# A change to a kernel

A Trainium2 kernel in raw Bass. Each change is traced through the code before it is run; then its result is given, and at the end why.

## The inputs

From the reference program:

~~~python
D_MODEL = 2048
BATCH = 1
SEQ = 256
DEPTH = 1
SSM_WIDTH = D_MODEL // 2
SSM_GROUP = 16
SSM_GROUPS = SSM_WIDTH // SSM_GROUP
SSM_STATE = 64
DT_MIN = 0.001
DT_MAX = 0.1
ATTN_HEADS = 8
HEAD_DIM = 128
ATTN_WIDTH = ATTN_HEADS * HEAD_DIM
MOBA_BLOCK = 256
MOBA_TOPK = 3
Q_BLOCK = 128
REL_BUCKETS = 32
REL_MAX_DIST = 128
D_FF = 4 * D_MODEL
N_MOD = 6
EPS = 1e-6
NEG_INF = -1e30
IN_WIDTH = SSM_WIDTH + 3 * ATTN_WIDTH + 2 * D_MODEL
NSA_WIDTH = D_MODEL // 2
NSA_HEADS = NSA_WIDTH // HEAD_DIM
NSA_KV_HEADS = max(1, NSA_HEADS // 4)
NSA_GROUP = NSA_HEADS // NSA_KV_HEADS
CMP_LEN = 32
CMP_STRIDE = 16
SLC_LEN = 64
N_SELECT = 16
FORCED_SCORE = 1e4
WINDOW = 512
WIN_BLOCK = 128
SLC_Q_CHUNK = 32
RNN_WIDTH = D_MODEL - NSA_WIDTH
RNN_BLOCKS = RNN_WIDTH // HEAD_DIM
RNN_BLOCK_DIM = RNN_WIDTH // RNN_BLOCKS
CONV_WIDTH = 4
LRU_C = 8.0
PEER_HEADS = 8
PEER_KEYS = 128
PEER_EXPERTS = PEER_KEYS * PEER_KEYS
PEER_TOPK = 16
PEER_DQ = 256
PEER_TOK_CHUNK = 128
ROPE_THETA = 10000.0
def setup_inputs(seed=0):
    out = dict(first_inputs(seed))
    for name, value in second_inputs(seed + 1).items():
        if name != "x":
            out[name + "_2"] = value
    return out
def setup_inputs(seed=0):
    import zlib
    import numpy as np
    out = dict(_drawn_inputs(seed))
    spreads = {}
    factors = {'rel_bias': 3.039,
     'norm_mix_g': 8.0,
     'ssm_a_re': 64.0,
     'ssm_a_im': 64.0,
     'ssm_log_dt': 64.0,
     'ssm_b_re': 64.0,
     'ssm_b_im': 64.0,
     'ssm_c_re': 64.0,
     'ssm_c_im': 64.0,
     'b_glu': 8.0,
     'norm_mlp_g': 5.101,
     'norm_mix_g_2': 6.627,
     'norm_ffn_g_2': 28.847,
     'q_norm_g_2': 8.0,
     'k_norm_g_2': 8.0,
     'cmp_pe_k_2': 185.983,
     'cmp_pe_v_2': 90.723,
     'gate_b_2': 6.156,
     'conv_b_2': 5.11,
     'lru_ba_2': 8.0,
     'lru_bi_2': 5.716,
     'out_g_attn_2': 58.659,
     'out_g_rnn_2': 67.644}
    for name, (base, spread) in spreads.items():
        noise = np.random.default_rng([zlib.crc32(name.encode()), seed]).standard_normal(out[name].shape)
        drawn = base * np.exp(spread * noise) if base else spread * noise
        out[name] = jnp.asarray(drawn.astype(out[name].dtype))
    for name, factor in factors.items():
        out[name] = (out[name] * factor).astype(out[name].dtype)
    return out
~~~

## The kernel

This version passes the check below. Parts that the changes do not touch are left out, as marked.

~~~python
from contextlib import ExitStack
import numpy as np
import concourse.bass as bass
from concourse import mybir
F32 = mybir.dt.float32
F32R = mybir.dt.float32r
I32 = mybir.dt.int32
U32 = mybir.dt.uint32
ALU = mybir.AluOpType
ACT = mybir.ActivationFunctionType
AX = mybir.AxisListType
P = 128
T = 256
D = 2048
DC = D // P
EPS = 1e-6
# ... lines 17 to 19 left out
    at = 0
# ... lines 21 to 33 left out
RAW, HI, AHEAD = 6, 4, 3
PAN = {}
def _panels():
    at = 0
# ... lines 38 to 42 left out
        PAN[name] = at
# ... lines 44 to 48 left out
def _heads():
    at = PAN["qkv"]
    for h in range(8):
# ... lines 52 to 56 left out
        if h == 0:
            first = at
# ... lines 59 to 64 left out
def _second():
    at = PAN["xr"]
    for first, n in ((0, 16), (34, 8), (32, 1), (66, 2), (33, 1), (68, 16), (58, 8), (42, 16), (16, 16)):
# ... lines 68 to 74 stand in the diff
class Chain:
    def __init__(self, engine, semaphore):
        self.engine, self.semaphore, self.n = engine, semaphore, 0
    def __call__(self, instruction, wait=True):
# ... lines 79 to 82 left out
    def wait(self):
        self.engine.wait_ge(self.semaphore, self.n)
GRP = {}
FREED = []
def _groups():
    at, count = 0, {"a": 0, "d": 0, "f": 0}
# ... lines 89 to 94 left out
        GRP[name] = at
# ... lines 96 to 99 left out
_groups()
def head_group(h):
    return GRP["head0"] if h == 0 else GRP["heads"] + 3 * (h - 1)
# ... lines 103 to 108 stand in the diff
def in2_panel(n):
    for name, first, count in (("xg", 29, 8), ("ksw", 21, 8), ("gl", 20, 1), ("q", 13, 7), ("q0", 12, 1), ("kv", 8, 4)):
        if n >= first:
# ... lines 112 to 117 left out
N2 = 32
PICKS = 128
# ... lines 120 to 143 left out
    before = [r for r in range(q) if PLACES[r] == PLACES[q]]
    return STEPS[before[-1]][:2] if before else None
PARTS = ((0, 0, 2), (0, 2, 5), (0, 5, 8), (1, 0, 2), (1, 2, 4), (1, 4, 6), (1, 6, 8))
# ... lines 147 to 167 left out
    at = 0
# ... lines 169 to 171 left out
    return at
CONSTS = _consts()
SEMS = """
# ... lines 175 to 181 stand in the diff
"""
def constants():
    out = np.zeros((P, CONSTS), np.float32)
    def put(name, value):
        at, n = CON[name]
# ... lines 187 to 201 left out
    add, mul = np.zeros((P, 2, 16), np.float32), np.zeros((P, 2, 16), np.float32)
# ... lines 203 to 221 left out
def build(nc, a):
    ctx = ExitStack()
    with ctx:
        def sb(name, shape, dt=F32):
            return ctx.enter_context(nc.sbuf_tensor(name, shape, dt))
# ... lines 227 to 229 left out
        ones = sb("ones", [P, P])
        mod = sb("mod", [P, 12 * DC])
        gain = sb("gain", [P, DC])
        rstd = sb("rstd", [P, 2, T])
        csil = sb("csil", [P, 2, DC])
        sg = sb("sg", [P, 4, T])
        mix = sb("mix", [P, 2, T])
        stat = sb("stat", [P, 5, 32])
        sp4 = sb("sp4", [P, 8])
        gate_t = sb("gate_t", [P, 2, 24])
        kcn = sb("kcn", [P, 32])
        kcn2 = sb("kcn2", [P, 32])
        kcr = sb("kcr", [P, 2, 32])
        vcx = sb("vcx", [P, 32])
        cs = sb("cs", [P, 3, 16])
        with ExitStack() as over:
            raws_r = over.enter_context(nc.sbuf_tensor("raws_r", [P, RAW, 8, P], F32R))
        w_lo = [raws_r[:, i, :, :] for i in range(RAW)]
# ... lines 248 to 255 left out
        w_hi = [sb(f"w_hi{i}", [P, 8, P], F32R) for i in range(HI)]
        opa_both = sb("opa_both", [P, DC, 2, T], F32R)
        opa_hi, opa_lo = opa_both[:, :, 0, :], opa_both[:, :, 1, :]
        acts = sb("acts", [P, 32, T])
        tmp = acts[:, 16:32, :]
        with ExitStack() as early:
            def es(name, shape, dt=F32):
                return early.enter_context(nc.sbuf_tensor(name, shape, dt))
# ... lines 264 to 268 left out
        idx_t = sb("idx_t", [P, 2 * PICKS], I32)
        with ExitStack() as over_b:
            wide_b = over_b.enter_context(nc.sbuf_tensor("wide_b", [P, 4, D], F32))
        opb_both = sb("opb_both", [P, DC, 2, T], F32R)
        opb_hi, opb_lo = opb_both[:, :, 0, :], opb_both[:, :, 1, :]
        def flat(ap):
            return ap.rearrange("p a t -> p (a t)")
# ... lines 276 to 278 left out
        c_x = flat(acts[:, 24:32, :]).rearrange("p (r g m) -> p r g m", r=2, g=32)
        ssm_flat = ssm_w[:, :, :, :, :].rearrange("p a b c t -> p (a b c t)")
        b_x = ssm_flat[:, 0:2048].rearrange("p (r g m) -> p r g m", r=2, g=32)
# ... lines 282 to 288 stand in the diff
        ab_tmp = a_raws[:, 2:4, :].rearrange("p r (g m) -> p r g m", g=32)
        ca_x = a_acc[:, 0:2, :].rearrange("p r (g m) -> p r g m", g=32)
        ab_t = a_acc[:, 2:4, :].rearrange("p r (j s) -> p r j s", j=8)
# ... lines 292 to 297 left out
        acc16 = a_acc[:, :, :].rearrange("p h (c t) -> p (h c) t", t=T)
        raw16 = a_raws[:, :, :].rearrange("p h (c t) -> p (h c) t", t=T)
        u_buf, r_buf = raw16[:, 0:8, :], raw16[:, 8:16, :]
        i_buf, q_buf = acts[:, 20:28, :], acc16[:, 5:13, :]
        def square_of(i):
# ... lines 303 to 313 stand in the diff
        score = flat(acts[:, 16:32, :]).rearrange("p (u k) -> p u k", u=32)
        p_acc = [flat(acts[:, 16 + 8 * c:24 + 8 * c, :]) for c in range(2)]
        top_v = flat(raw16[:, 0:2, :]).rearrange("p (u k) -> p u k", u=32)
        top_i = flat(raw16[:, 2:4, :]).rearrange("p (u k) -> p u k", u=32)
        top_u = top_i.bitcast(U32)
        top_f = flat(raw16[:, 4:6, :]).rearrange("p (u k) -> p u k", u=32)
# ... lines 320 to 328 left out
        ps = ctx.enter_context(nc.psum_tensor("ps", [P, 8, 512], F32))
        S = {n: ctx.enter_context(nc.semaphore("s_" + n)) for n in SEMS.split()}
# ... lines 331 to 333 left out
        def col(name, j=0, n=1):
            at = COL[name][0] + j
            return cols[:, at:at + n]
# ... lines 337 to 339 left out
        ident = cst("ident")
# ... lines 341 to 344 left out
        UNITS = 16
        mean2, rs2 = [mix[:, :, :], sg[:, 0:2, :]], [rstd[:, :, :], sg[:, 2:4, :]]
        def modcol(v, n=DC, j=0):
            return mod[:, v * DC + j:v * DC + j + n]
        def wait_freed(engine, group):
            name, count = FREED[group]
            engine.wait_ge(S[name], count)
# ... lines 352 to 413 left out
        def _(pe):
            def mm(out, lhs, rhs, start, stop):
                return nc.tensor.matmul(out, lhs, rhs, start=start, stop=stop)
# ... lines 417 to 441 left out
            def linear(p0, g0, rhs, groups=16, ready=None, beat=None, swapped=False, sums=None, between=None,
                       both=None):
                def half(j, x):
                    if both is not None:
                        wide_panel(halves(p0, j, swapped)[x], j % 4, both, 8 * x, x == 0, x == 1,
                                   ready if j == 0 else None)
                        return
                    panel(halves(p0, j, swapped)[x], ps[:, j % 4, 0:T], rhs, 8 * x, x == 0, x == 1,
                          ready if j == 0 else None)
                for j in range(groups):
                    if g0 + j >= 4:
                        wait_freed(pe, g0 + j - 4)
                    half(j, 0)
                    if not (swapped and j < 4):
                        half(j, 1)
                    elif j == 3:
                        for i in range(4):
                            half(i, 1)
                    if between:
                        between(j)
                    if beat is not None and (beat + j) % BEATS == 0:
                        ada_sums(2 + (beat + j) // BEATS)
                    if sums and (j >= 5 if swapped else j >= 2):
                        for k in range(4) if swapped and j == 5 else (j - 2,):
                            sums(k)
                if sums:
                    sums(groups - 2)
                    sums(groups - 1).then_inc(S["ss"], 1)
            def plain_sums(base):
                def add(k):
                    pe.wait_ge(S["sq"], base + k + 1)
                    return mm(ps[:, 6, 0:T], ones[:, :], tmp[:, k, :], k == 0, k == DC - 1)
                return add
# ... lines 475 to 556 left out
            def drive(j):
                if j:
                    pe.wait_ge(S["wdone"], j)
                for r in range(2):
                    for i in range(4):
                        rows = slice(32 * i, 32 * i + 32)
                        out = ps[:, 4 + i, r * N_CHUNK:(r + 1) * N_CHUNK]
                        mm(out, ab_t[rows, r, j, :], u_even[j][rows], True, False)
                        m = mm(out, b_t[rows, r, j, :], u_odd[j][rows], False, True)
                m.then_inc(S["vmm"], 1)
# ... lines 567 to 697 left out
            linear(PAN["out"], GRP["out"], opa, ready=("op", 16, 4), beat=0, swapped=True, sums=plain_sums(4),
                   both=opa_both)
            for q in range(4):
                linear(PAN["ff"] + 64 * q, GRP[f"ff1_{q}"], opa, ready=("op", 20, 2), beat=16 + 32 * q, swapped=q == 0,
                       both=opa_both)
# ... lines 703 to 706 left out
            def part(n, x):
# ... lines 708 to 724 left out
            def square_sums(i):
                pe.wait_ge(S["zsq"], i + 1)
                mm(ps[:, 4 + i % 2, :], ones[:, :], flat(square_of(i)), True, True).then_inc(S["zss"], 1)
            def swap_pair(k):
                pe.wait_ge(S["zy"], k + 1)
# ... lines 730 to 745 stand in the diff
            pe.wait_ge(S["uop"], 1)
            recurrent(0)
# ... lines 748 to 750 left out
            pe.wait_ge(S["lsig"], 16)
            mm(ps[:, 6, :], cst("swap"), flat(acts[:, 8:10, :]), True, True).then_inc(S["zsw"], 1)
# ... lines 753 to 766 left out
            pe.wait_ge(S["zmean"], 2)
            square_sums(3)
            pe.wait_ge(S["zrot"], 2)
            swap_pair(2)
            pe.wait_ge(S["blkd"], 1)
            pe.wait_ge(S["zmean"], 3)
            compress(0)
            pe.wait_ge(S["zrot"], 3)
            swap_pair(3)
# ... lines 776 to 791 stand in the diff
            for qc in range(2):
                m = nc.tensor.transpose(ps[:, 6, qc * P:(qc + 1) * P], acc16[:, 4, qc * P:(qc + 1) * P], ident)
# ... lines 794 to 800 left out
            pe.wait_ge(S["kcd"], 1)
            pe.wait_ge(S["vctc"], 1)
# ... lines 803 to 832 left out
            def attend(n):
# ... lines 834 to 839 left out
                if 5 <= n < N2 + 5:
# ... lines 841 to 851 left out
                    m.then_inc(S["pv"], 1)
            for i in range(12):
                part(31 + i // 2, i % 2)
                if i == 0:
                    pe.wait_ge(S["ptct"], 4)
# ... lines 857 to 870 stand in the diff
                for b in range(4):
                    for k in range(4):
# ... lines 873 to 875 left out
            for x in range(2):
                p = PAN["keys"] + x
                pe.wait_ge(S["lo"], p + 1)
                for c in range(2):
                    for b in range(8):
# ... lines 881 to 885 left out
                        hi, lo = opb_hi[:, hp, c * P:(c + 1) * P], opb_lo[:, hp, c * P:(c + 1) * P]
# ... lines 887 to 909 left out
        def _(act):
            link = Chain(act, S["chain_a"])
            split_n = [0]
            def split_to(limit):
                for p in range(split_n[0], min(limit, PANELS)):
                    act.wait_ge(land[p % RAW], 16 * (BEFORE + p // RAW + 1))
                    if p >= HI:
                        act.wait_ge(S["panel"], p - HI + 1)
                    nc.scalar.activation(w_hi[p % HI][:, :, :].rearrange("p b n -> p (b n)"), raw[p % RAW],
                                         ACT.Copy).then_inc(S["hi"], 1)
                    split_n[0] = p + 1
# ... lines 921 to 928 left out
            def keep_up(p0, n, swapped=False, square=None):
                for j in range(n):
                    split_to(halves(p0, j, swapped)[1] + 1 + AHEAD)
                    if square and j:
                        square(j - 1)
                if square:
                    square(n - 1)
            def square_row(group):
                def put(k):
                    wait_freed(act, group + k)
                    nc.scalar.activation(tmp[:, k, :], x_res[:, k, :], ACT.Square).then_inc(S["sq"], 1)
                return put
            def square_twice(group):
                def put(k):
                    wait_freed(act, group + k)
                    nc.scalar.activation(tmp[:, k, :], x_res[:, k, :], ACT.Square).then_inc(S["sq"], 1)
                    nc.scalar.activation(acts[:, k, :], x_res[:, k, :], ACT.Square,
                                         scale=col("norm_final_g", k)).then_inc(S["sq"], 1)
                return put
            def inverse_root(out, x):
                link(nc.scalar.activation(out, x, ACT.Ln))
                return nc.scalar.activation(out, out, ACT.Exp, scale=-0.5)
# ... lines 951 to 957 left out
            def operand(n, shift):
                act.wait_ge(S["gn"], n + 1)
                for j in range(8):
                    act.wait_ge(S["nt"], 8 * n + j + 1)
                    for k in range(2 * j, 2 * j + 2):
                        link(nc.scalar.activation(tmp[:, k, :], tmp[:, k, :], ACT.Identity, bias=shift[:, k:k + 1],
                                                  scale=gain[:, k:k + 1]), wait=False)
                    link.wait()
                    s = slice(2 * j, 2 * j + 2)
                    nc.scalar.activation(opa_hi[:, s, :], tmp[:, s, :], ACT.Copy).then_inc(S["nh"], 1)
            def root(n, out, x):
# ... lines 969 to 988 stand in the diff
            act.wait_ge(S["ang"], 1)
            for k in range(2):
# ... lines 991 to 1102 left out
            def take_group(n):
                p = in2_panel(n)
                split_to(p + 2 + AHEAD)
                act.wait_ge(S["panel"], p + 2)
                place = IN2_PLACES[n] if n < 33 else None
                dst = acts[:, place, :] if place is not None else acc16[:, 4 if n == 20 else n - 33, :]
                A(dst, ps[:, in2_bank(n), 0:T], ACT.Copy).then_inc(S["freed_a"], 1)
# ... lines 1110 to 1150 left out
            take_group(20)
            wait_freed(act, GRP["in2"] + 20)
            A(acc16[:, 4, :], acc16[:, 4, :], ACT.Sigmoid, bias=col("gate_b_2")).then_inc(S["gsig"], 1)
# ... lines 1154 to 1160 stand in the diff
            inverse_root(kcr[:, 1, 0:30], kcr[:, 0, 0:30]).then_inc(S["krs"], 1)
            take_group(22)
            square(4)
            take_group(23)
            take_group(24)
            pair_root(4)
            square(5)
            take_group(25)
            take_group(26)
            pair_root(5)
            take_group(27)
            act.wait_ge(S["cmx"], 1)
# ... lines 1173 to 1179 stand in the diff
                    ins = A(v_tok2[:, :, 2 * b + v, :], ps[:, 2 + 2 * b, 2 * v * P:2 * (v + 1) * P].rearrange(
                        "p (k d) -> p k d", k=2), ACT.Copy)
                ins.then_inc(S["vtc2"], 1)
            take_group(30)
            for b in range(4):
# ... lines 1185 to 1190 stand in the diff
                else:
# ... lines 1192 to 1211 stand in the diff
                done = halves(PAN["wq"], j, True)[1] + 1
                split_to(done + AHEAD)
                act.wait_ge(S["panel"], done)
                A(opb_hi[:, j, :], ps[:, j % 4, 0:T], ACT.Copy).then_inc(S["hid"], 1)
            split_to(PANELS)
            for b in range(8):
                act.wait_ge(S["hft"], b + 1)
                c = b // 4
                A(hf[c][:, (b % 4) * 512:(b % 4 + 1) * 512], ps[:, b, :], ACT.Copy).then_inc(S["hfc"], 1)
# ... lines 1221 to 1224 left out
            def soften(part):
                c, h0, h1 = PARTS[part]
# ... lines 1227 to 1231 left out
            for c in range(2):
# ... lines 1233 to 1235 left out
                for i, k in enumerate(BY_PE):
# ... lines 1237 to 1240 left out
                    A(mix[:, i % 2, 0:P], ident, ACT.Identity,
                      scale=dots_t[:, c * PICKS + k:c * PICKS + k + 1]).then_inc(S["diag"], 1)
# ... lines 1243 to 1329 left out
        def _(dve):
            link = Chain(dve, S["chain_v"])
            V = nc.vector
            TT, TS, STT = V.tensor_tensor, V.tensor_scalar, V.scalar_tensor_tensor
            rest_n = [0]
            def rest_to(limit):
                for p in range(rest_n[0], min(limit, PANELS)):
                    dve.wait_ge(S["hi"], p + 1)
                    TT(w_lo[p % RAW].rearrange("p b n -> p (b n)"), raw[p % RAW],
                       w_hi[p % HI][:, :, :].rearrange("p b n -> p (b n)").bitcast(F32),
                       ALU.subtract).then_inc(S["lo"], 1)
                    rest_n[0] = p + 1
# ... lines 1342 to 1405 left out
            def refine(r, mean):
                link(TT(mean, mean, r, ALU.mult))
                link(TT(mean, mean, r, ALU.mult))
                link(TS(mean, mean, -0.5, 1.5, ALU.mult, ALU.add))
                link(TT(r, r, mean, ALU.mult))
# ... lines 1411 to 1669 left out
            def add_gated(p0, gate, beat=None, swapped=False):
                for j in range(16):
                    done = halves(p0, j, swapped)[1] + 1
                    rest_to(done + AHEAD)
                    dve.wait_ge(S["panel"], done)
                    link(STT(x_res[:, j, :], ps[:, j % 4, 0:T], modcol(gate, 1, j), x_res[:, j, :], ALU.mult, ALU.add))
                    STT(x_res[:, j, :], ps[:, j % 4, T:2 * T], modcol(gate, 1, j), x_res[:, j, :], ALU.mult,
                        ALU.add).then_inc(S["freed_d"], 1)
                    if beat is not None:
                        on_beat(beat + j)
# ... lines 1680 to 1717 left out
            def conv(half):
# ... lines 1719 to 1730 left out
                ins = TT(opb_lo[:, d_, :], u_buf[:, s_, :], opb_hi[:, d_, :].bitcast(F32), ALU.subtract)
# ... lines 1732 to 1737 left out
            def rotate(c, bank, n, t):
                z = acts[:, c:c + 2, :]
                dve.wait_ge(S["zsw"], n + 1)
                link(TT(t, ps[:, bank, :].rearrange("p (a t) -> p a t", a=2), sinb, ALU.mult), wait=False)
                link(TT(z, z, cosb, ALU.mult))
                TT(z, z, t, ALU.add).then_inc(S["zrot"], 1)
            def turn_blocks(x, c0, pe_name):
                for g in range(2):
                    at = acts[:, c0 + g, :]
                    src = bass.AP(at.tensor, at.offset, [at.ap[0], [1, 32], [16, 15]])
                    dst = blk[x].rearrange("p (l m) -> p l m", m=30)[:, :, 15 * g:15 * g + 15]
# ... lines 1749 to 1756 stand in the diff
            def scale_pair(k):
                dve.wait_ge(S["zrs"], k + 1)
                refine(rs2[k % 2], mean2[k % 2])
                z = acts[:, PAIRS[k]:PAIRS[k] + 2, :]
                g = col("q_norm_g_2") if k < 4 else col("k_norm_g_2", k - 3)
                STT(z, z, g, rs2[k % 2], ALU.mult, ALU.mult).then_inc(S["zy"], 1)
            def turn_pair(k):
                if k >= 2:
# ... lines 1765 to 1789 stand in the diff
            conv(0)
            rest_to(kv + AHEAD)
            wait_freed(dve, GRP["in2"] + 7)
# ... lines 1793 to 1795 left out
            dve.wait_ge(S["zrot"], 1)
# ... lines 1797 to 1799 left out
            wait_freed(dve, GRP["in2"] + 11)
            turn_blocks(1, 14, "cmp_pe_v_2").then_inc(S["blkd"], 1)
# ... lines 1802 to 1839 stand in the diff
            refine(kcr[:, 1, 0:30], kcr[:, 0, 0:30])
            STT(kcn[:, 0:30], kcn[:, 0:30], col("k_norm_g_2", 0), kcr[:, 1, 0:30], ALU.mult, ALU.mult).then_inc(
                S["kcd"], 1)
            dve.wait_ge(S["vctp"], 1)
            TS(vct[0:15], ps[0:15, 3, 0:2 * P].rearrange("p (g d) -> p g d", g=2), 1.0, None,
               ALU.mult).then_inc(S["vctc"], 1)
# ... lines 1846 to 1866 left out
            TT(pcx, pcx, cs[:, 0, :].unsqueeze(2).broadcast_to([P, 16, 15]), ALU.subtract).then_inc(S["cmx"], 1)
# ... lines 1868 to 1874 left out
            link(V.reciprocal(cs[:, 0, :], cs[:, 0, :]))
            dve.wait_ge(S["gtc"], 1)
            g0 = gate_t[:, :, :].rearrange("p c (h k) -> p h c k", k=3)[:, :, :, 0]
# ... lines 1878 to 1883 stand in the diff
            for i in range(12):
                rest_to(xg + 5 + i + AHEAD)
                for n in range(3 * i, 3 * i + 3):
# ... lines 1887 to 1915 stand in the diff
            for j in range(16):
                rest_to(halves(PAN["wq"], j, True)[1] + 1 + AHEAD)
                dve.wait_ge(S["hid"], 64 + j + 1)
                TT(opb_lo[:, j, :], ps[:, j % 4, 0:T], opb_hi[:, j, :].bitcast(F32), ALU.subtract).then_inc(
                    S["freed_d"], 1)
            def best16(units, src, values, indices):
                for r in range(2):
                    s8_ = slice(8 * r, 8 * r + 8)
                    for u in range(units):
                        link(V.max(values[:, u, s8_], src[:, u, :]), wait=False)
                    link.wait()
                    for u in range(units):
                        link(V.max_index(indices[:, u, s8_], values[:, u, s8_], src[:, u, :]), wait=False)
                    link.wait()
                    if r == 0:
                        for u in range(units):
                            link(V.match_replace(src[:, u, :], values[:, u, s8_], src[:, u, :], -3e38), wait=False)
# ... lines 1933 to 1951 stand in the diff
                    whole, part_f, out = dec[x][:, vs, :], dec[2 + x][:, vs, :], dec[4 + x][:, vs, :]
                    link(TS(whole.bitcast(I32), pick[:, vs, :].bitcast(I32), arg, None, op))
                    link(V.tensor_copy(part_f, whole.bitcast(I32)))
                    link(TT(hot, part_f.unsqueeze(3).broadcast_to(sh), iota.broadcast_to(sh), ALU.is_equal))
# ... lines 1956 to 1962 stand in the diff
                n, vs = h1 - h0, slice(8 * c + h0, 8 * c + h1)
                g3 = gsm_t.rearrange("p (u k) -> p u k", u=16)[:, vs, :]
                dve.wait_ge(S["gg"], part + 1)
# ... lines 1966 to 1972 left out
            def finish(c):
                for b in range(4):
                    dve.wait_ge(S["tout"], 4 * c + b + 1)
                    for k in range(4):
                        xs = x_res[:, 4 * b + k, c * P:(c + 1) * P]
                        ins = STT(xs, ps[:, 4 * c + b, k * P:(k + 1) * P], modcol(11, 1, 4 * b + k), xs, ALU.mult,
                                  ALU.add)
                        if k < 3:
                            link(ins, wait=False)
                        else:
                            link.wait()
                            ins.then_inc(S["xout"], 1)
            for c in range(2):
                for k in range(PICKS):
                    n, at = 2 * c * PICKS + k, c * PICKS + k
# ... lines 1988 to 1994 stand in the diff
                    V.tensor_tensor_reduce(gslot[n % SLOTS], gslot[n % SLOTS], hf[c], 1.0, 0.0, ALU.mult, ALU.add,
                                           dots_t[:, at:at + 1]).then_inc(S["used"], 1)
# ... lines 1997 to 2038 left out
    q, kc, vc, ks, vs, kw, vw, gl, xr, xg = np.split(
        w2, np.cumsum([1024, 256, 256, 256, 256, 256, 256, 24, 1024]), axis=1)
# ... lines 2041 to 2057 left out
        at, n = COL[name]
# ... lines 2059 to 2082 left out
def kernel(**inputs):
# ... lines 2084 to 2089 left out
    a["line"] = nc.dram_tensor("bias_line", (8, P * 3 * P), F32, kind="Internal").ap()
# ... lines 2091 to 2096 left out
~~~

## The check

Each version is built for the chip and then run in the instruction-level simulator with its race detector on. The run must end, and the outputs must be finite and agree with the reference within bounds. A version can fail by a data race, a semaphore race, a deadlock, NaN or inf, wrong values, a read of memory that it has not written, or a refusal by the build. The simulator fills memory that was never written with NaN and refuses most reads of bytes that still belong to an earlier tile. The race detector takes semaphore waits and drains, with what follows from them, as order. Queue order serves between TensorE's matmuls and transposes, except in the row-tile case below; on another engine it does not order a compute instruction's write after an earlier compute instruction's read, whatever the distance. It also counts as data races, when nothing orders them, two engines on one PSUM bank and 32-partition quadrant, reads included; two matmuls from different row tiles of one tiling mode into one bank and quadrant; and two Pool instructions in which different Q7 cores both read or both write the same 16 partitions, the cores being counted from each operand's start partition. A wait on an engine's compute instruction covers its earlier compute instructions. Most reads of SBUF or PSUM bytes last written under another tensor's name are refused, padding included.

## Change 1, to the kernel above

~~~diff
--- before.py
+++ after.py
@@ -68,7 +68,7 @@
         ORDER[at:at + n] = range(PAN["xr"] + first, PAN["xr"] + first + n)
         at += n
 _second()
-for _start in (PAN["u"], PAN["out"], PAN["ff"], PAN["xr"], PAN["wq"]):
+for _start in (PAN["u"], PAN["out"], PAN["ff"], PAN["xr"], PAN["out2"], PAN["wq"]):
     ORDER[_start:_start + 8] = [_start + i for i in (0, 2, 4, 6, 1, 3, 5, 7)]
 def halves(p0, j, swapped):
     return (p0 + j, p0 + 4 + j) if swapped and j < 4 else (p0 + 2 * j, p0 + 2 * j + 1)
@@ -103,6 +103,7 @@
 ADA_GROUPS, HALVES = 6, 4
 SC = float(P) ** -0.5
 TWO_PI = (6.28125, 0.0019350051879882812, 3.0199159819e-07)
+SQUARES = (8, 9, 14, 15, 16, 17, 18, 19)
 IN2_PLACES = (*range(20, 28), 8, 9, 14, 15, *range(8), None, 10, 11, 12, 13, 16, 17, 18, 19, 28, 29, 30, 31)
 def in2_bank(n):
     return n % 4 if n < 21 else n % 2
@@ -175,7 +176,7 @@
 small xload rload bload land0 land1 land2 land3 land4 land5 aland0 aland1 aland2 aland3 aland4 aland5 bland0 bland1 bland2 bland3 hi lo panel freed_a freed_d init sigc csl ada adan
 adaps adacol sq ss mean rs nt nh op chain_v chain_p chain_a par ang sin bf ab k0 k0c bt btc cs cx vmm wdone prod
 ymm yadd yg ghi glo gmul msig mterm hid fhalf fsum ffc line_ps line line_out bias vt vtc sc sm ex pn tp ptc pv ov
-uop gn zsq zss zmean zrs zy zsw zrot blkd lsig lsq lgel gsig scan rnn kcc ksq kss kmean krs kcd vcc vctp vctc
+uop gn zsq zss zmean zrs zy zsw zrot blkd lsig lsq lgel gsig rnn kcc ksq kss kmean krs kcd vcc vctp vctc
 vtt2 vtc2 gtt gtc csc cmx cex cpn cpt ptct ysq yss ymean yrs yy yhi yop hft hfc scc eix g1 gg used
 gat0 gat1 gat2 gat3 gat4 gat5 gat6 gat7
 gat8 gat9 gat10 gat11 gat12 gat13 used_p wgt gel diag padd tout xout store
@@ -282,7 +283,7 @@
         b_f = ssm_flat[:, 2048:4096].rearrange("p (r g m) -> p r g m", r=2, g=32)
         b_tmp = ssm_cs[:, :, :, :, :].rearrange("p a b c t -> p (a b c t)")[:, 0:2048].rearrange(
             "p (r g m) -> p r g m", r=2, g=32)
-        p_buf = acts[:, 24:28, :]
+        p_buf = wide_b[:, 2, 1024:2048].rearrange("p (u t) -> p u t", u=4)
         pt_buf = mix
         bias = [sg[:, h, :] if h < 2 else acts[:, 22 + h, :] for h in range(8)]
         ab_f = a_raws[:, 0:2, :].rearrange("p r (g m) -> p r g m", g=32)
@@ -303,11 +304,11 @@
             return acts[:, 28 + 2 * (i % 2):30 + 2 * (i % 2), :]
         blk = [flat(acts[:, i:i + 4, :])[:, 0:960] for i in (10, 16)]
         opb_flat = opb_both[:, :, :, :].rearrange("p k x t -> p (k x t)")
-        blk_hi = [opb_flat[:, 2048 * i:2048 * i + 960] for i in range(2)]
-        blk_lo = [opb_flat[:, 2048 * i + 1024:2048 * i + 1984] for i in range(2)]
+        blk_both = [opb_flat[:, 2048 * i:2048 * i + 1920].rearrange("p (l x m) -> p l x m", l=32, x=2) for i in range(2)]
         turn_of = [acc16[:, 2 * i:2 * i + 2, :] for i in range(2)]
-        v_tok2 = flat(acts[:, 20:24, :]).rearrange("p (k v d) -> p k v d", k=2, v=4)
-        pct = flat(acc16[:, 5:13, :]).rearrange("p (u q) -> p u q", u=16)
+        v_tok2 = wide_b[:, 2, 0:1024].rearrange("p (k v d) -> p k v d", k=2, v=4)
+        pct = wide_b[:, 3, :].rearrange("p (u q) -> p u q", u=16)
+        turned = [acc16[0:60, 15, i * P:(i + 1) * P] for i in range(2)]
         pc = acc16[:, 13, :].rearrange("p (u n) -> p u n", u=16)
         vct = acc16[:, 14, :].rearrange("p (g d) -> p g d", g=2)
         hf = [flat(acts[:, 8 * c:8 * c + 8, :]) for c in range(2)]
@@ -730,16 +731,14 @@
                 mm(ps[:, 6 + k % 2, :], cst("swap"), flat(acts[:, PAIRS[k]:PAIRS[k] + 2, :]), True, True).then_inc(
                     S["zsw"], 1)
             def compress(x):
+                out = ps[0:60, 4 + x, 0:P]
                 for j in range(4):
                     p = PAN["cmp"] + 4 * x + j
                     pe.wait_ge(S["lo"], p + 1)
                     for b in range(8):
-                        at = 30 * (8 * j + b)
-                        hi, lo = blk_hi[x][:, at:at + 30], blk_lo[x][:, at:at + 30]
-                        first, last = j + b == 0, j == 3 and b == 7
-                        mm(ps[:, 4 + x, 0:30], w_hi[p % 4][:, b, :], hi, first, False)
-                        mm(ps[:, 4 + x, 0:30], w_hi[p % 4][:, b, :], lo, False, False)
-                        m = mm(ps[:, 4 + x, 0:30], w_lo[p % RAW][:, b, :], hi, False, last)
+                        both = blk_both[x][:, 8 * j + b, :, :].rearrange("p x m -> p (x m)")
+                        mm(out, both, w_hi[p % 4][:, b, :], j + b == 0, False)
+                        m = mm(out, both, w_lo[p % RAW][:, b, :], False, j == 3 and b == 7)
                     m.then_inc(S["panel"], 1)
             for n in range(8, 12):
                 group(n)
@@ -776,16 +775,20 @@
             pe.wait_ge(S["zmean"], 4)
             compress(1)
             group(21)
-            pe.wait_ge(S["ksq"], 1)
+            pe.wait_ge(S["kcc"], 1)
             wait_freed(pe, GRP["in2"] + 20)
-            mm(ps[:, 2, 0:30], ones[:, :], kcn2[:, 0:30], True, True).then_inc(S["kss"], 1)
+            mm(ps[:, 2, 0:30], turned[0], ident[0:60, 0:30], True, False)
+            mm(ps[:, 2, 0:30], turned[0], ident[0:60, 30:60], False, True).then_inc(S["kss"], 1)
             group(22)
             pe.wait_ge(S["vcc"], 1)
             for g in range(2):
-                m = nc.tensor.transpose(ps[0:15, 3, g * P:(g + 1) * P], vcx[:, 15 * g:15 * g + 15], ident)
+                out = ps[0:15, 3, g * P:(g + 1) * P]
+                mm(out, ident[0:60, 15 * g:15 * g + 15], turned[1], True, False)
+                m = mm(out, ident[0:60, 30 + 15 * g:45 + 15 * g], turned[1], False, True)
             m.then_inc(S["vctp"], 1)
+            pe.wait_ge(S["ksq"], 1)
+            mm(ps[:, 2, 0:30], ones[:, :], kcn2[:, 0:30], True, True).then_inc(S["kss"], 1)
             group(23)
-            pe.wait_ge(S["kcc"], 1)
             square_sums(4)
             pe.wait_ge(S["gsig"], 1)
             pe.wait_ge(S["zrot"], 4)
@@ -857,14 +860,20 @@
                     pe.wait_ge(S["vtc2"], 2)
                 for n in range(3 * i, 3 * i + 3):
                     attend(n)
+            def attended_sums(k):
+                pe.wait_ge(S["ysq"], k + 1)
+                return mm(ps[:, 4, 0:T], ones[:, :], acts[:, SQUARES[k], :], k == 0, k == 7)
+            pe.wait_ge(S["sm"], UNITS + 32)
+            for k in range(7):
+                attended_sums(k)
             attend(36)
-            for x in range(2):
-                pe.wait_ge(S["ysq"], x + 1)
-                src = i_buf if x == 0 else r_buf
-                for k in range(8):
-                    m = mm(ps[:, 2, x * T:(x + 1) * T], ones[:, :], src[:, k, :], k == 0, k == 7)
-                m.then_inc(S["yss"], 1)
-            linear(PAN["out2"], GRP["out2"], opb, ready=("yop", 0, 8), sums=plain_sums(52), both=opb_both)
+            attended_sums(7).then_inc(S["yss"], 1)
+            pe.wait_ge(S["ysq"], 9)
+            for k in range(8):
+                m = mm(ps[:, 5, 0:T], ones[:, :], r_buf[:, k, :], k == 0, k == 7)
+            m.then_inc(S["yss"], 1)
+            linear(PAN["out2"], GRP["out2"], opb, ready=("yop", 0, 2), swapped=True, sums=plain_sums(52),
+                   both=opb_both)
             linear(PAN["wq"], GRP["wq"], opa, ready=("op", 36, 2), swapped=True)
             wait_freed(pe, GRP["wq"] + 15)
             for c in range(2):
@@ -969,20 +978,20 @@
                 act.wait_ge(S["mean"], n)
                 nc.scalar.activation(out, x, ACT.Sqrt).then_inc(S["rs"], 1)
             def attend(n):
+                if 4 <= n < N2 + 4:
+                    u = n - 4
+                    nk = P * (u // 2 % 2 + 1)
+                    act.wait_ge(S["tp"], UNITS + u + 1)
+                    if u >= 2:
+                        act.wait_ge(S["pv"], UNITS + u - 1)
+                    nc.scalar.activation(pt_buf[:, u % 2, 0:nk], ps[:, 6 + u % 2, 0:nk], ACT.Copy).then_inc(
+                        S["ptc"], 1)
                 if n < N2:
                     nk = P * (n // 2 % 2 + 1)
                     act.wait_ge(S["sm"], UNITS + n + 1)
                     nc.scalar.activation(p_buf[:, n % 4, 0:nk], p_buf[:, n % 4, 0:nk], ACT.Exp,
                                          bias=stat[:, 0, n:n + 1], scale=-1.0,
                                          accum_out=stat[:, 2, n:n + 1]).then_inc(S["ex"], 1)
-                if 2 <= n < N2 + 2:
-                    u = n - 2
-                    nk = P * (u // 2 % 2 + 1)
-                    act.wait_ge(S["tp"], UNITS + u + 1)
-                    if u >= 2:
-                        act.wait_ge(S["pv"], UNITS + u - 1)
-                    nc.scalar.activation(pt_buf[:, u % 2, 0:nk], ps[:, 6 + u % 2, 0:nk], ACT.Copy).then_inc(
-                        S["ptc"], 1)
             act.wait_ge(S["small"], 32)
             for b, name in enumerate(("c", "c_2")):
                 nc.scalar.activation(csil[:, b, :], col(name, 0, DC), ACT.Sigmoid).then_inc(S["sigc"], 1)
@@ -1154,7 +1163,7 @@
             split_to(PAN["cmp"] + 4)
             pair_root(3)
             split_to(PAN["ksw"])
-            act.wait_ge(S["kcc"], 1)
+            act.wait_ge(S["kcc"], 2)
             A(kcn2[:, 0:30], kcn[:, 0:30], ACT.Square).then_inc(S["ksq"], 1)
             take_group(21)
             act.wait_ge(S["kmean"], 1)
@@ -1173,7 +1182,6 @@
             A(pc[:, :, 0:15], pc[:, :, 0:15], ACT.Exp, scale=SC).then_inc(S["cex"], 1)
             take_group(28)
             take_group(29)
-            act.wait_ge(S["scan"], 1)
             for b in range(2):
                 act.wait_ge(S["vtt2"], b + 1)
                 for v in range(2):
@@ -1185,6 +1193,9 @@
                 act.wait_ge(S["cpt"], b + 1)
                 A(pct[0:15, 4 * b:4 * b + 4, :], ps[0:15, (5, 3, 6, 7)[b], :].rearrange("p (u q) -> p u q", u=4),
                   ACT.Copy).then_inc(S["ptct"], 1)
+            def square_head(h):
+                act.wait_ge(S["ov"], UNITS + 2 * h + 2)
+                A(acts[:, SQUARES[h], :], acts[:, h, :], ACT.Square).then_inc(S["ysq"], 1)
             for i in range(12):
                 if i % 2:
                     take_group(31 + i // 2)
@@ -1192,20 +1203,33 @@
                     split_to(in2_panel(31 + i // 2) + 1 + AHEAD)
                 for n in range(3 * i, 3 * i + 3):
                     attend(n)
+                    if n >= 10 and n % 4 == 2:
+                        square_head((n - 10) // 4)
+                if i == 10:
+                    wait_freed(act, GRP["in2"] + 32)
+                    A(acts[:, 28:32, :], acts[:, 28:32, :], ACT.Gelu).then_inc(S["lgel"], 1)
             wait_freed(act, GRP["in2"] + 36)
-            A(acts[:, 28:32, :], acts[:, 28:32, :], ACT.Gelu).then_inc(S["lgel"], 1)
             A(acc16[:, 0:4, :], acc16[:, 0:4, :], ACT.Gelu).then_inc(S["lgel"], 1)
+            square_head(7)
+            link(A(stat[:, 4, 0:1], stat[:, 0, 0:1], ACT.Sqrt, scale=0.0), wait=False)
             split_to(PAN["out2"] + AHEAD)
-            act.wait_ge(S["ov"], UNITS + 16)
-            A(i_buf, acts[:, 0:8, :], ACT.Square).then_inc(S["ysq"], 1)
+            def y_root(x):
+                act.wait_ge(S["ymean"], x + 1)
+                A(rstd[:, x, :], mix[:, x, :], ACT.Sqrt).then_inc(S["yrs"], 1)
+            def y_high(i):
+                act.wait_ge(S["yy"], i + 1)
+                s = slice(2 * i, 2 * i + 2)
+                A(opb_hi[:, s, :], acts[:, s, :] if i < 4 else u_buf[:, 2 * i - 8:2 * i - 6, :], ACT.Copy).then_inc(
+                    S["yhi"], 1)
+            y_root(0)
             act.wait_ge(S["rnn"], 1)
             A(r_buf, u_buf, ACT.Square).then_inc(S["ysq"], 1)
-            act.wait_ge(S["ymean"], 1)
-            inverse_root(rs2[0], mean2[0]).then_inc(S["yrs"], 1)
-            for x in range(2):
-                act.wait_ge(S["yy"], x + 1)
-                A(opb_hi[:, 8 * x:8 * x + 8, :], acts[:, 0:8, :] if x == 0 else u_buf, ACT.Copy).then_inc(S["yhi"], 1)
-            keep_up(PAN["out2"], 16, False, square_row(GRP["out2"]))
+            for i in range(2):
+                y_high(i)
+            y_root(1)
+            for i in range(2, 8):
+                y_high(i)
+            keep_up(PAN["out2"], 16, True, square_row(GRP["out2"]))
             root(5, rstd[:, 1, :], rstd[:, 0, :])
             operand(3, modcol(9))
             for j in range(16):
@@ -1749,8 +1773,10 @@
                     link(TT(dst, src, col(pe_name, 0, 32).unsqueeze(2).broadcast_to([P, 32, 15]), ALU.add),
                          wait=False)
                 link.wait()
-                link(TS(blk_hi[x], blk[x], 1.0, None, ALU.mult))
-                return TT(blk_lo[x], blk[x], blk_hi[x].bitcast(F32), ALU.subtract)
+                whole = blk[x].rearrange("p (l m) -> p l m", m=30)
+                hi, lo = blk_both[x][:, :, 0, :], blk_both[x][:, :, 1, :]
+                link(TS(hi, whole, 1.0, None, ALU.mult))
+                return TT(lo, whole, hi.bitcast(F32), ALU.subtract)
             def mean_of(i):
                 dve.wait_ge(S["zss"], i + 1)
                 TS(flat(mean2[i % 2]), ps[:, 4 + i % 2, :], 1.0 / P, EPS, ALU.mult, ALU.add).then_inc(S["zmean"], 1)
@@ -1765,25 +1791,24 @@
                     dve.wait_ge(S["zrot"], k)
                 rotate(PAIRS[k], 6 + k % 2, k + 1, turn_of[k % 2])
             halves8 = [slice(4 * i, 4 * i + 4) for i in range(2)]
-            def decay(x):
-                r = r_buf[:, halves8[x], :]
-                link(TS(r, r, 1.0, None, ALU.add))
-                for k in range(4):
-                    link(V.reciprocal(r_buf[:, 4 * x + k, :], r_buf[:, 4 * x + k, :]), wait=False)
-                link.wait()
+            def decay(k):
+                if k == 0:
+                    dve.wait_ge(S["lsq"], 1)
+                    link(TS(r_buf, r_buf, 1.0, None, ALU.add))
+                link(V.reciprocal(r_buf[:, k, :], r_buf[:, k, :]), wait=False)
             def drive(x):
                 r, q, i, u = (b[:, halves8[x], :] for b in (r_buf, q_buf, i_buf, u_buf))
+                link.wait()
                 link(TT(i, i, u, ALU.mult), wait=False)
                 link(TT(q, q, r, ALU.mult))
+            def join(x):
+                r, q, i = (b[:, halves8[x], :] for b in (r_buf, q_buf, i_buf))
                 link(STT(q, q, 2.0, i, ALU.mult, ALU.mult), wait=False)
                 link(TS(r, r, 2.0, -1.0, ALU.mult, ALU.add))
             def scan(x):
                 for k in range(4 * x, 4 * x + 4):
-                    ins = V.tensor_tensor_scan(u_buf[:, k, :], r_buf[:, k, :], q_buf[:, k, :], 0.0, ALU.mult, ALU.add)
-                    if k < 7:
-                        link(ins, wait=False)
-                    else:
-                        ins.then_inc(S["scan"], 1)
+                    link(V.tensor_tensor_scan(u_buf[:, k, :], r_buf[:, k, :], q_buf[:, k, :], 0.0, ALU.mult, ALU.add),
+                         wait=False)
             xr, kv, q, gl, cmp, ksw, xg = (PAN[name] for name in ("xr", "kv", "q", "gl", "cmp", "ksw", "xg"))
             rest_to(xr + 9 + AHEAD)
             wait_freed(dve, GRP["in2"] + 3)
@@ -1802,38 +1827,33 @@
             dve.wait_ge(S["blkd"], 1)
             rest_to(q + 6 + AHEAD)
             scale_pair(0)
-            dve.wait_ge(S["lsq"], 1)
-            decay(0)
             rest_to(q + 8 + AHEAD)
             mean_of(1)
             turn_pair(0)
-            dve.wait_ge(S["lsig"], 16)
-            drive(0)
             rest_to(q + 10 + AHEAD)
             scale_pair(1)
-            decay(1)
             rest_to(q + 12 + AHEAD)
             mean_of(2)
             turn_pair(1)
-            drive(1)
             rest_to(q + 14 + AHEAD)
             scale_pair(2)
-            scan(0)
             rest_to(gl + 2 + AHEAD)
             mean_of(3)
             turn_pair(2)
             rest_to(cmp + 2 + AHEAD)
             scale_pair(3)
-            scan(1)
             rest_to(cmp + 4 + AHEAD)
             turn_pair(3)
             dve.wait_ge(S["panel"], cmp + 4)
-            TS(kcn[:, 0:30], ps[:, 4, 0:30], 1.0, None, ALU.mult).then_inc(S["kcc"], 1)
+            TS(turned[0], ps[0:60, 4, 0:P], 1.0, None, ALU.mult).then_inc(S["kcc"], 1)
             rest_to(cmp + 8 + AHEAD)
             dve.wait_ge(S["panel"], cmp + 8)
-            TS(vcx[:, 0:30], ps[:, 5, 0:30], 1.0, None, ALU.mult).then_inc(S["vcc"], 1)
+            TS(turned[1], ps[0:60, 5, 0:P], 1.0, None, ALU.mult).then_inc(S["vcc"], 1)
             rest_to(ksw + 2 + AHEAD)
             dve.wait_ge(S["kss"], 1)
+            TS(kcn[:, 0:30], ps[:, 2, 0:30], 1.0, None, ALU.mult).then_inc(S["kcc"], 1)
+            rest_to(ksw + 3 + AHEAD)
+            dve.wait_ge(S["kss"], 2)
             TS(kcr[:, 0, 0:30], ps[:, 2, 0:30], 1.0 / P, EPS, ALU.mult, ALU.add).then_inc(S["kmean"], 1)
             rest_to(ksw + 4 + AHEAD)
             dve.wait_ge(S["krs"], 1)
@@ -1878,6 +1898,11 @@
             link(TT(cs[:, 2, :].rearrange("p (h c) -> p h c", c=2), cs[:, 0, :].rearrange("p (h c) -> p h c", c=2),
                     g0, ALU.mult))
             TT(pcx, pcx, cs[:, 2, :].unsqueeze(2).broadcast_to([P, 16, 15]), ALU.mult).then_inc(S["cpn"], 1)
+            rest_to(xg + 2 + AHEAD)
+            decay(0)
+            decay(1)
+            rest_to(xg + 4 + AHEAD)
+            decay(2)
             def unit_gate(n):
                 at = 3 * (n // 4) + 1 + n % 2
                 return gate_t[:, n // 2 % 2, at:at + 1]
@@ -1887,29 +1912,70 @@
                     attend(n, unit_gate)
                     if n >= 7 and n % 2:
                         take_out((n - 7) // 2)
+                if i == 0:
+                    decay(3)
+                elif i == 1:
+                    dve.wait_ge(S["lsig"], 16)
+                    drive(0)
+                elif i == 2:
+                    join(0)
+                elif 3 <= i < 7:
+                    decay(i + 1)
+                elif i == 7:
+                    drive(1)
+                elif i == 8:
+                    join(1)
+                elif i < 11:
+                    scan(i - 9)
+                else:
+                    link.wait()
+                    dve.wait_ge(S["lgel"], 1)
+                    link(TT(u_buf[:, 0:4, :], u_buf[:, 0:4, :], acts[:, 28:32, :], ALU.mult), wait=False)
             take_out(15)
             dve.wait_ge(S["lgel"], 2)
-            link(TT(u_buf[:, 0:4, :], u_buf[:, 0:4, :], acts[:, 28:32, :], ALU.mult), wait=False)
-            TT(u_buf[:, 4:8, :], u_buf[:, 4:8, :], acc16[:, 0:4, :], ALU.mult).then_inc(S["rnn"], 1)
-            dve.wait_ge(S["yss"], 2)
-            TS(flat(mean2[0]), ps[:, 2, :], 1.0 / 1024, EPS, ALU.mult, ALU.add).then_inc(S["ymean"], 1)
-            dve.wait_ge(S["yrs"], 1)
-            refine(rs2[0], mean2[0])
-            outs = (acts[:, 0:8, :], u_buf)
-            for x in range(2):
-                for k in range(8):
-                    ins = STT(outs[x][:, k, :], outs[x][:, k, :], col("out_g_2", 8 * x + k), rs2[0][:, x, :],
-                              ALU.mult, ALU.mult)
-                    if k < 7:
+            link(TT(u_buf[:, 4:8, :], u_buf[:, 4:8, :], acc16[:, 0:4, :], ALU.mult))
+            link.wait()
+            V.tensor_copy(stat[:, 4, 1:2], stat[:, 0, 0:1]).then_inc(S["rnn"], 1)
+            def y_mean(x):
+                dve.wait_ge(S["yss"], x + 1)
+                TS(mix[:, x, :], ps[:, 4 + x, 0:T], 1.0 / 1024, EPS, ALU.mult, ALU.add).then_inc(S["ymean"], 1)
+            def y_root(x):
+                dve.wait_ge(S["yrs"], x + 1)
+                link(V.reciprocal(rstd[:, x, :], rstd[:, x, :]))
+                refine(rstd[:, x, :], mix[:, x, :])
+            def y_scale(i):
+                for k in range(2 * i, 2 * i + 2):
+                    y = acts[:, k, :] if k < 8 else u_buf[:, k - 8, :]
+                    ins = STT(y, y, col("out_g_2", k), rstd[:, i // 4, :], ALU.mult, ALU.mult)
+                    if k % 2 == 0:
                         link(ins, wait=False)
                     else:
                         link.wait()
                         ins.then_inc(S["yy"], 1)
-            for x in range(2):
-                dve.wait_ge(S["yhi"], x + 1)
-                TT(opb_lo[:, 8 * x:8 * x + 8, :], outs[x], opb_hi[:, 8 * x:8 * x + 8, :].bitcast(F32),
-                   ALU.subtract).then_inc(S["yop"], 1)
-            add_gated(PAN["out2"], 8)
+            def y_low(i):
+                dve.wait_ge(S["yhi"], i + 1)
+                s = slice(2 * i, 2 * i + 2)
+                TT(opb_lo[:, s, :], acts[:, s, :] if i < 4 else u_buf[:, 2 * i - 8:2 * i - 6, :],
+                   opb_hi[:, s, :].bitcast(F32), ALU.subtract).then_inc(S["yop"], 1)
+            y_mean(0)
+            y_root(0)
+            y_scale(0)
+            y_scale(1)
+            y_low(0)
+            y_mean(1)
+            y_scale(2)
+            y_low(1)
+            y_scale(3)
+            y_low(2)
+            y_root(1)
+            y_low(3)
+            for i in range(4, 8):
+                y_scale(i)
+                if i > 4:
+                    y_low(i - 1)
+                rest_to(PAN["out2"] + AHEAD + i - 3)
+            y_low(7)
+            add_gated(PAN["out2"], 8, None, True)
             norm_gain("norm_ffn_g_2", modcol(10)).then_inc(S["gn"], 1)
             row_root(5, 4)
             operand(3, rstd[:, 1, :])
@@ -1933,19 +1999,31 @@
                         link.wait()
             iota = cst("iota16").unsqueeze(1).unsqueeze(1)
             def choose(part):
+                rank_keys(part)
+                rank_pairs(part)
+                name_rows(part)
+            def spans(part):
                 c, h0, h1 = PARTS[part]
-                n, us, vs = h1 - h0, slice(16 * c + 2 * h0, 16 * c + 2 * h1), slice(8 * c + h0, 8 * c + h1)
-                sh = [P, n, 16, 16]
+                return c, h0, h1 - h0, slice(16 * c + 2 * h0, 16 * c + 2 * h1), slice(8 * c + h0, 8 * c + h1)
+            def rank_keys(part):
+                c, h0, n, us, vs = spans(part)
                 best16(2 * n, score[:, us, :], top_v[:, us, :], top_u[:, us, :])
                 link(V.tensor_copy(top_f[:, us, :], top_u[:, us, :]), wait=False)
+                link.wait()
+            def rank_pairs(part):
+                c, h0, n, us, vs = spans(part)
+                sh = [P, n, 16, 16]
                 tv = top_v[:, us, :].rearrange("p (u h) k -> p u h k", h=2)
-                tf = top_f[:, us, :].rearrange("p (u h) k -> p u h k", h=2)
                 c4 = cand[:, 0:n, :].rearrange("p u (a b) -> p u a b", a=16)
                 link(TT(c4, tv[:, :, 0, :].unsqueeze(3).broadcast_to(sh),
                         tv[:, :, 1, :].unsqueeze(2).broadcast_to(sh), ALU.add))
                 best16(n, cand[:, 0:n, :], val[:, vs, :], pick[:, vs, :].bitcast(U32))
                 g3 = gsm_t.rearrange("p (u k) -> p u k", u=16)[:, vs, :]
                 TT(g3, val[:, vs, :], val[:, vs, 0:1].broadcast_to([P, n, 16]), ALU.subtract).then_inc(S["g1"], 1)
+            def name_rows(part):
+                c, h0, n, us, vs = spans(part)
+                sh = [P, n, 16, 16]
+                tf = top_f[:, us, :].rearrange("p (u h) k -> p u h k", h=2)
                 at = 2048 * c + 256 * h0
                 hot = flat(acts[:, 16:32, :])[:, at:at + 256 * n].rearrange("p (u k a) -> p u k a", u=n, k=16)
                 for x, (op, arg) in enumerate(((ALU.logical_shift_right, 4), (ALU.bitwise_and, 15))):
@@ -1956,7 +2034,7 @@
                     link(TT(hot, hot, tf[:, :, x, :].unsqueeze(2).broadcast_to(sh), ALU.mult))
                     link(V.tensor_reduce(out, hot, AX.X, ALU.add))
                 link(STT(dec[6][:, vs, :], dec[4][:, vs, :], 128.0, dec[5][:, vs, :], ALU.mult, ALU.add))
-                V.tensor_copy(idx_t[:, 128 * c + 16 * h0:128 * c + 16 * h1].rearrange("p (u k) -> p u k", k=16),
+                V.tensor_copy(idx_t[:, 128 * c + 16 * h0:128 * c + 16 * (h0 + n)].rearrange("p (u k) -> p u k", k=16),
                               dec[6][:, vs, :]).then_inc(S["eix"], 1)
             def normalise(part):
                 c, h0, h1 = PARTS[part]
@@ -1988,7 +2066,12 @@
                     if c == 1 and k == 16:
                         finish(0)
                     if c == 0 and k == 8:
-                        choose(2)
+                        rank_keys(2)
+                    if c == 0 and k == 20:
+                        rank_pairs(2)
+                    if c == 0 and k == 32:
+                        name_rows(2)
+                    if c == 0 and k == 44:
                         for part in range(3):
                             normalise(part)
                     dve.wait_ge(S[f"gat{n % SLOTS}"], 16 * (n // SLOTS + 1))
~~~

### Trace

1. Hunks in order.
- ORDER: `PAN["out2"]` joins the swapped starts.
- `SQUARES` names acts rows 8, 9, 14-19. Semaphore `scan` goes.
- `p_buf`, `v_tok2` and `pct` move to `wide_b` rows 2 and 3. `blk_both` replaces `blk_hi`/`blk_lo`, and `turned` is acc16 row 15, partitions 0-59.
- PE compress writes `ps[0:60, 4 + x, 0:P]`. The k fold and v fold become ident matmuls in banks 2 and 3, and `kss` rises twice.
- PE tail: `attended_sums` in bank 4, rnn sums in bank 5, `out2` swapped.
- ACT attend: the `ptc` copy moves to lag 4, ahead of the Exp.
- ACT: the wait becomes `kcc` >= 2, and the `scan` wait goes.
- ACT tail: `square_head`, earlier Gelu, `y_root`, `y_high`.
- DVE: `turn_blocks` layout; decay/drive/join/scan split and moved into the attention loop, with decay 0-2 just ahead of it.
- DVE: `kcc` now rises twice, with a second `kss` wait.
- DVE tail: `y_mean`, `y_root`, `y_scale`, `y_low` with interleaved `rest_to`.
- DVE `choose` is split in three, with later calls in the gather loop.

2. Compress layout. `blk_both[x]` is (l 32, x 2, m 30) = 1920 floats, inside each 2048 stride. The stationary `both` has 60 columns and the moving weight 128, so the output is 60 by 128. Rows 0-29 hold the hi product and 30-59 the lo product. `ident[0:60, 0:30]` plus `ident[0:60, 30:60]` adds them. K = 60 on both operands, starting at partition 0. The v fold uses columns 15g and 30+15g, the same sum. The values close.

3. Does the new memory clash? `wide_b` (4 x 2048 floats) is followed by `opb_both` (16 x 2 x 256 = 8192 floats) after `over_b` closes, so they share bytes. `blk_both` lies in floats 0-3967, and v_tok2, p_buf and pct in floats 4096-8191. v_tok2 and pct are written by ACT under `wide_b`; pct writes partitions 0:15. The writer of p_buf's scores is in left-out lines. `y_high` writes opb only behind `ymean`, which needs `yss` 1, issued by PE after `attend(36)`. This closes, apart from the left-out writer.

4. Are the SQUARES rows free? IN2_PLACES gives n = 8-11 rows 8, 9, 14, 15 (kv), and n = 25-28 rows 16-19. `square(4)` follows take_group(22) and `square(5)` follows 24, so the keys are n = 21-24, rows 10-13. Rows 16-19 are therefore values, transposed before `vtt2`, which ACT waits on. `square_head(0)` at n = 10 needs ov UNITS+2, take_out(1), issued by DVE at its n = 9. `square_head(6)` at n = 34 needs take_out(13), DVE n = 33. `square_head(7)` follows take_out(15). `ysq` reaches 8, then 9 with the rnn square. Closed.

5. The k-compression handshake. ACT runs `split_to(PAN["cmp"] + 4)`, `pair_root(3)`, `split_to(PAN["ksw"])`, then `act.wait_ge(S["kcc"], 2)`, then the Square into kcn2, then `take_group(21)`. The limit of `split_to` is exclusive, so the last panel with a high part at that wait is ksw-1, and `hi` is ksw.

6. DVE before the second `kcc`: `TS(turned[0], ...)` raises kcc to 1. Then comes `rest_to(cmp + 8 + AHEAD)`, the turned[1] copy, `rest_to(ksw + 2 + AHEAD)`, `dve.wait_ge(S["kss"], 1)`, and only then the TS into kcn that raises kcc to 2. Could these `rest_to` calls be met already? `rest_to` loops `for p in range(rest_n[0], ...)` with `dve.wait_ge(S["hi"], p + 1)`. compress uses the 8 panels cmp..cmp+7 and group(21) follows, so ksw = cmp+8. The first call's last panel is ksw+2, needing hi >= ksw+3; the second reaches ksw+4, needing ksw+5.

7. Can anything else raise `hi`? It rises in `split_to` on ACT, and ACT is parked on kcc >= 2. `take_group(21)`, which would split through p + 2 + AHEAD = ksw+5, is behind that wait. An earlier split past ksw is excluded as far as printed: take_group(20) reaches gl + 2 + AHEAD, and the two limits after it are cmp+4 and ksw. `pair_root` is in left-out lines, but the explicit split to ksw after it would be idle if that went further.

8. Does the old wait show the difference? In the old order kcc 1 was raised right after `panel` >= cmp+4, before `rest_to(cmp + 8 + AHEAD)`. ACT then passed, split the ksw panels in take_group(21), and DVE continued. In the new order DVE waits for hi = ksw+1 while rest_n is at most ksw, and ACT waits for kcc = 2, which DVE raises later. PE is caught too: group(21) precedes kss 1 and needs `lo` for ksw panels, which `rest_to` makes. The cycle is ACT (kcc 2) -> DVE (hi ksw+1) -> ACT.

9. The tail. After `y_scale(4)` DVE calls `rest_to(PAN["out2"] + AHEAD + 1)`, so p = out2+3 needs hi = out2+4. ACT's last call was `split_to(PAN["out2"] + AHEAD)`, ending at out2+2, and `keep_up` comes only after `y_high(7)`. `y_high(5)` waits yy >= 6, which `y_scale(5)` raises after that `rest_to`. Nothing printed between them splits a panel. This is a second cycle of the same shape, met later.

10. The `y` chain otherwise: yss 1 -> ymean 1 -> yrs 1 -> yy 1, 2 -> yhi 1, 2 matches on both engines. `y_low(2)` needs yhi 3, and ACT's `y_root(1)` before it needs ymean 2, already given. The banks: bank 4 is entered after sm UNITS+32, and bank 5 after ysq 9. mix is rewritten after yss 1, behind PE's last read of pt_buf.

11. The recurrence moved: drive(0) at i = 1 has `link.wait()` after decays 0-3. join(0) follows a waited link. decay 4-7 run at i = 3-6, drive(1) at 7, join(1) at 8, scans at 9 and 10, then `link.wait()` before the Gelu product at 11. lgel 1 comes from ACT at i = 10. i_buf and q_buf no longer lie under p_buf, v_tok2 and pct. Closed.

12. Weighing. The first fault met is the kcc >= 2 wait placed ahead of the splitting of the ksw panels, while DVE needs those high parts before it can raise kcc to 2. It depends on no schedule, as every link is queue order on one engine plus a semaphore wait. The out2 cycle of step 9 would stop the run later. The run is expected to stop with ACT, DVE and PE waiting, before any output.

Verdict before the run: it deadlocks (chance of passing: 3 in 100).

### Result

The version deadlocked.

~~~text
DeadlockException: Deadlock detected!
simulate(): machine quiescent with 53 timeline(s) still parked — deadlock:
  core 0 I-1221: parked on SemWait { wait: SyncWait { sync_type: semaphore, id: 122, ant_name: Some("s_panel"), wait_mode: sem_ge_imm, wait_value: Some(509), wait_reg: None }, receive_overhead_ns: 0 }
  core 0 I-13353: parked on SemWait { wait: SyncWait { sync_type: semaphore, id: 121, ant_name: Some("s_lo"), wait_mode: sem_ge_imm, wait_value: Some(509), wait_reg: None }, receive_overhead_ns: 29 }
~~~

## Trying a fix

Steps 5 to 8 found the cycle: PE parked on s_lo 509 is likely `group(21)` at panel 508, with s_panel 509 likely a load waiting behind it. Step 9's cycle needs mending too, as does `rest_to(ksw + 3 + AHEAD)` ahead of `kmean`.

~~~diff
--- before.py
+++ after.py
@@ -1164,7 +1164,7 @@
             pair_root(3)
             split_to(PAN["ksw"])
+            take_group(21)
             act.wait_ge(S["kcc"], 2)
             A(kcn2[:, 0:30], kcn[:, 0:30], ACT.Square).then_inc(S["ksq"], 1)
-            take_group(21)
             act.wait_ge(S["kmean"], 1)
             inverse_root(kcr[:, 1, 0:30], kcr[:, 0, 0:30]).then_inc(S["krs"], 1)
@@ -1230,4 +1230,6 @@
             for i in range(2, 8):
                 y_high(i)
+                if i > 3:
+                    split_to(PAN["out2"] + AHEAD + i - 3)
             keep_up(PAN["out2"], 16, True, square_row(GRP["out2"]))
             root(5, rstd[:, 1, :], rstd[:, 0, :])
@@ -1853,5 +1855,4 @@
             dve.wait_ge(S["kss"], 1)
             TS(kcn[:, 0:30], ps[:, 2, 0:30], 1.0, None, ALU.mult).then_inc(S["kcc"], 1)
-            rest_to(ksw + 3 + AHEAD)
             dve.wait_ge(S["kss"], 2)
             TS(kcr[:, 0, 0:30], ps[:, 2, 0:30], 1.0 / P, EPS, ALU.mult, ALU.add).then_inc(S["kmean"], 1)
~~~

`take_group(21)` now splits through ksw+4, all that DVE asks for before `kcc` 2 and `kmean`; the next `rest_to` is fed by `take_group(22)` after `krs`. In the tail each `split_to` equals DVE's limit, and its deepest `panel` wait, out2+3, needs only first halves, ready by `y_low(3)`. The risk is a race or refusal hidden by the deadlock, in the moved buffers, the 60-row folds or the split `choose`. Chance of passing: 72 in 100.

The patched version passed the check.

The run confirms that all three edits together end the deadlock; none was tested alone, and the patched version was not run on a chip. The patch cures the fault and adds no wait: it reorders ACT's queue, splits earlier in the tail and drops one `rest_to`. It gives up the square into `kcn2` ahead of `take_group(21)`, and the low part of panel ksw+5 before `kmean`. That `s_lo` 509 is PE in `group(21)` and `s_panel` 509 a load was a guess at left-out lines: the message names no engine, and it prints neither ACT's wait on `kcc` nor DVE's on `hi`.

## Why change 1 failed

The rule comes from the code: `split_to(limit)` stops before `limit`, and `rest_to` waits `hi` >= p + 1 for each panel. So every `rest_to` ahead of an awaited increment has to be covered by a `split_to` ahead of the wait. Before the change `kcc` 1 was raised ahead of `rest_to(cmp + 8 + AHEAD)` and released ACT.

A chip would hang too: the Trainium skill on debugging hangs lists unsatisfiable semaphore waits as a cause.

The trace in hindsight. The forecast was right, by the right cause; steps 5 to 8 decided it.

Step 7 is false in "would split through p + 2 + AHEAD = ksw+5": the limit is exclusive, so the last panel is ksw+4. Recounted that way, the `rest_to` before `kmean` needs panel ksw+5, a cycle the trace never names.

Step 9's out2 cycle recounts correctly, but no run reached it unpatched. The patched version splits there up to each limit that DVE asks for.

The failing run does not settle the memory and recurrence steps; the patched version's pass under the check supports them. Step 3's p_buf writer and step 7's `pair_root` rested on left-out lines.

To carry over. When a wait is raised or an increment moved later on engines that also feed a shared panel pipeline, compare the exclusive limits: every `rest_to` that precedes the awaited increment must be covered by a `split_to` that precedes the wait, and the recount must go on past the first cycle.
